# A change to a kernel

A Trainium2 kernel in Tile. Each change is traced through the code before it is run; then its result is given, and at the end why.

## The inputs

From the reference program:

~~~python
D_MODEL = 2048
BATCH = 1
SEQ = 512
DEPTH = 1
CHUNK = 64
Q_BLOCK = 128
SB_HEAD_DIM = 64
SB_WIDTH = D_MODEL // 2
SB_HEADS = SB_WIDTH // SB_HEAD_DIM
CONV_GROUP_DIM = 64
CONV_WIDTH = D_MODEL // 4
CONV_GROUPS = CONV_WIDTH // CONV_GROUP_DIM
CONV_KERNEL = 31
SG_HEAD_DIM = 128
SG_WIDTH = D_MODEL // 4
SG_HEADS = SG_WIDTH // SG_HEAD_DIM
SG_CHUNK = 128
D_MIX = SB_WIDTH + CONV_WIDTH + SG_WIDTH
D_IN_PROJ = 3 * SB_WIDTH + 2 * CONV_WIDTH + 2 * SG_WIDTH
D_FF = ((8 * D_MODEL // 3 + 255) // 256) * 256
FFN_CONV_KERNEL = 3
EPS = 1e-6
kernel_name = 'hybrid_sb_conformer_sgmlp_block'
_first_inputs = setup_inputs
_narrow_inputs = setup_inputs
~~~

The reference program's inputs, by name, type and shape:

~~~text
x: float32 [1, 512, 2048]
mix_norm: float32 [1, 2048]
w_in: float32 [1, 2048, 5120]
conv_w: float32 [1, 31, 512]
conv_b: float32 [1, 512]
conv_ln_g: float32 [1, 512]
conv_ln_b: float32 [1, 512]
sg_v_norm: float32 [1, 512]
sg_w: float32 [1, 4, 128, 128]
sg_b: float32 [1, 4, 128]
merge_norm: float32 [1, 2048]
w_out: float32 [1, 2048, 2048]
ffn_norm: float32 [1, 2048]
w_gate: float32 [1, 2048, 5632]
w_up: float32 [1, 2048, 5632]
ffn_conv_w: float32 [1, 3, 5632]
ffn_conv_b: float32 [1, 5632]
w_down: float32 [1, 5632, 2048]
final_norm: float32 [2048]
~~~

## The kernel

This version passes the check below.

~~~python
from contextlib import ExitStack
import concourse.bass as bass
import concourse.tile as tile
from concourse import mybir
from concourse.masks import make_identity
from concourse._compat import with_exitstack
F32 = mybir.dt.float32
F32R = mybir.dt.float32r
AF = mybir.ActivationFunctionType
ALU = mybir.AluOpType
P = 128
S = 512
D = 2048
KT = D // P
NT = S // P
DFF = 5632
NF = DFF // P
SBW = 1024
O_K, O_V, O_CV, O_SG = 1024, 2048, 3072, 4096
CVW = 512
SGW = 512
TAPS = 31
EPS = 1e-6
@with_exitstack
def trunk_kernel(
    ctx: ExitStack,
    tc: tile.TileContext,
    x, mix_norm, w_in, conv_w, conv_b, conv_ln_g, conv_ln_b, sg_v_norm, sg_w, sg_b,
    merge_norm, w_out, ffn_norm, w_gate, w_up, ffn_conv_w, ffn_conv_b, w_down, final_norm,
    out,
):
    nc = tc.nc
    x, out = x[0], out[0]
    w_in, w_out, w_gate, w_up, w_down = w_in[0], w_out[0], w_gate[0], w_up[0], w_down[0]
    const = ctx.enter_context(tc.tile_pool(name="const", bufs=1))
    act = ctx.enter_context(tc.tile_pool(name="act", bufs=32))
    wp = ctx.enter_context(tc.tile_pool(name="wp", bufs=3))
    sb = ctx.enter_context(tc.tile_pool(name="sb", bufs=1))
    psum = ctx.enter_context(tc.tile_pool(name="psum", bufs=1, space=bass.MemoryType.PSUM))
    NS2K = 38
    def s2k(name, dt=F32):
        return sb.tile([P, S], dt, tag="s2k", bufs=NS2K, name=name)
    def mm(name):
        return psum.tile([P, S], F32, tag="mm", bufs=4, name=name)
    def zz(name):
        return psum.tile([P, S], F32, tag="zz", bufs=4, name=name)
    def act_tile(name):
        return act.tile([P, S], F32R, tag="act", name=name)
    ident = const.tile([P, P], F32, name="ident")
    make_identity(nc, ident)
    rows_a = const.tile([64, P], F32, name="rows_a")
    for i, (v, n) in enumerate(((mix_norm, 16), (merge_norm, 16), (ffn_norm, 16))):
        nc.scalar.dma_start(out=rows_a[16 * i : 16 * i + n, :], in_=v[0].rearrange("(k p) -> k p", p=P))
    for i, v in enumerate((conv_b, conv_ln_g, conv_ln_b, sg_v_norm)):
        nc.scalar.dma_start(out=rows_a[48 + 4 * i : 52 + 4 * i, :], in_=v[0].rearrange("(k p) -> k p", p=P))
    xblk = []
    for b in range(4):
        t = [s2k(f"x_{b}_{tt}") for tt in range(NT)]
        for tt in range(NT):
            nc.sync.dma_start(out=t[tt], in_=x[tt * P : (tt + 1) * P, b * S : (b + 1) * S])
        xblk.append(t)
    rows_c = const.tile([TAPS * 4, P], F32, name="rows_c")
    nc.scalar.dma_start(out=rows_c, in_=conv_w[0].rearrange("k (c p) -> (k c) p", p=P))
    rows_f = [const.tile([2 * NF, P], F32, name=f"rows_f{i}") for i in range(2)]
    nc.scalar.dma_start(out=rows_f[0], in_=ffn_conv_w[0, 0:2].rearrange("k (c p) -> (k c) p", p=P))
    nc.scalar.dma_start(out=rows_f[1][0:NF, :], in_=ffn_conv_w[0, 2].rearrange("(c p) -> c p", p=P))
    nc.scalar.dma_start(out=rows_f[1][NF : 2 * NF, :], in_=ffn_conv_b[0].rearrange("(c p) -> c p", p=P))
    sgb = const.tile([P, SGW], F32, name="sgb")
    nc.scalar.dma_start(out=sgb, in_=sg_b[0].rearrange("h i -> (h i)").partition_broadcast(P))
    def columns(rows, n, name):
        ps = zz(f"ps_{name}")
        nc.tensor.transpose(out=ps[:, 0:n], in_=rows, identity=ident[0:n, 0:n])
        t = const.tile([P, n], F32, name=name)
        nc.vector.tensor_copy(t, ps[:, 0:n])
        return t
    cols_a = columns(rows_a, 64, "cols_a")
    def gcol(i):
        return cols_a[:, i : i + 1]
    ones_f = const.tile([P, P], F32, name="ones_f")
    nc.gpsimd.memset(ones_f, 1.0)
    ones128 = const.tile([P, P], F32, name="ones128")
    nc.gpsimd.memset(ones128, 1.0 / 128)
    ones64 = const.tile([P, P], F32, name="ones64")
    nc.gpsimd.memset(ones64, 0.0)
    nc.gpsimd.memset(ones64[0:64, 0:64], 1.0 / 64)
    nc.gpsimd.memset(ones64[64:128, 64:128], 1.0 / 64)
    tri_f = const.tile([P, P], F32, name="tri_f")
    nc.gpsimd.memset(tri_f, -1.0)
    nc.gpsimd.affine_select(
        out=tri_f, in_=tri_f, pattern=[[-1, P]], base=0, channel_multiplier=1,
        compare_op=ALU.is_ge, fill=0.0,
    )
    tri = const.tile([P, P], F32R, name="tri")
    nc.gpsimd.tensor_copy(tri, tri_f)
    negones = const.tile([P, P], F32R, name="negones")
    nc.gpsimd.tensor_scalar_mul(negones, ones_f, -1.0)
    neghalf = const.tile([P, 1], F32, name="neghalf")
    nc.gpsimd.memset(neghalf, -0.5)
    eps_t = const.tile([P, 1], F32, name="eps_t")
    nc.gpsimd.memset(eps_t, EPS)
    def rstd_cols(out_, in_, n):
        nc.gpsimd.tensor_scalar(out=out_, in0=in_, scalar1=1.0 / n, scalar2=EPS, op0=ALU.mult, op1=ALU.add)
        nc.gpsimd.tensor_tensor(out=out_, in0=out_, in1=neghalf.to_broadcast(list(out_.shape)), op=ALU.pow)
    def rstd_wide(out_, ms):
        nc.scalar.activation(out_, ms, AF.Ln, bias=eps_t)
        nc.scalar.activation(out_, out_, AF.Exp, scale=-0.5)
        t = s2k("newton")
        nc.gpsimd.tensor_tensor(out=t, in0=out_, in1=out_, op=ALU.mult)
        nc.vector.scalar_tensor_tensor(out=t, in0=ms, scalar=EPS, in1=t, op0=ALU.add, op1=ALU.mult)
        nc.gpsimd.tensor_scalar(out=t, in0=t, scalar1=-0.5, scalar2=1.5, op0=ALU.mult, op1=ALU.add)
        nc.gpsimd.tensor_tensor(out=out_, in0=out_, in1=t, op=ALU.mult)
    def split(hi, lo, src, eng_hi=None, eng_lo=None):
        if eng_hi is None:
            nc.scalar.copy(hi, src)
        else:
            eng_hi.tensor_copy(hi, src)
        (eng_lo or nc.vector).tensor_tensor(out=lo, in0=src, in1=hi.bitcast(F32), op=ALU.subtract)
    last_load = [None]
    def wchunk(src, k0, nk, c0, ncol):
        raw = wp.tile([P, nk, ncol], F32, tag="raw", bufs=3, name="w_raw")
        last_load[0] = nc.sync.dma_start(
            out=raw, in_=src[k0 * P : (k0 + nk) * P, c0 : c0 + ncol].rearrange("(k p) c -> p k c", p=P)
        )
        hi = wp.tile([P, nk, ncol], F32R, tag="whi", bufs=3, name="w_hi")
        lo = wp.tile([P, nk, ncol], F32R, tag="wlo", bufs=2, name="w_lo")
        with tc.high_priority(1500):
            split(hi, lo, raw)
        return hi, lo
    def mm3(o, lh, ll, rh, rl, first, last):
        nc.tensor.matmul(o, lhsT=lh, rhs=rh, start=first, stop=False, skip_group_check=True)
        nc.tensor.matmul(o, lhsT=lh, rhs=rl, start=False, stop=False, skip_group_check=True)
        return nc.tensor.matmul(o, lhsT=ll, rhs=rh, start=False, stop=last, skip_group_check=True)
    def proj_t(src, c0, h):
        banks = [mm("pt") for _ in range(2)]
        for kq in range(KT // 4):
            hi, lo = wchunk(src, 4 * kq, 4, c0, 256)
            for kk in range(4):
                kt = 4 * kq + kk
                for m in range(2):
                    cs = slice(m * P, (m + 1) * P)
                    mm3(banks[m], hi[:, kk, cs], lo[:, kk, cs], h[kt][0], h[kt][1], kt == 0, kt == KT - 1)
        return banks
    def proj_n(src, c0, h):
        banks = [mm("pn") for _ in range(2)]
        for kq in range(KT // 4):
            hi, lo = wchunk(src, 4 * kq, 4, c0, 256)
            for kk in range(4):
                kt = 4 * kq + kk
                for tt in range(NT):
                    ts_ = slice(tt * P, (tt + 1) * P)
                    half = (tt % 2) * 256
                    mm3(
                        banks[tt // 2][:, half : half + 256],
                        h[kt][0][:, ts_], h[kt][1][:, ts_], hi[:, kk, :], lo[:, kk, :],
                        kt == 0 and tt % 2 == 0, kt == KT - 1,
                    )
        return banks
    def token_stats(parts, name):
        rs = const.tile([P, NT], F32, name=f"rstd_{name}")
        for tt in range(NT):
            acc = const.tile([P, 4], F32, name=f"ssq_{name}{tt}")
            for b in range(4):
                junk = s2k("junk")
                nc.scalar.activation(junk, parts[b][tt], AF.Square, accum_out=acc[:, b : b + 1])
            nc.gpsimd.tensor_tensor(out=acc[:, 0:2], in0=acc[:, 0:2], in1=acc[:, 2:4], op=ALU.add)
            nc.gpsimd.tensor_tensor(out=acc[:, 0:1], in0=acc[:, 0:1], in1=acc[:, 1:2], op=ALU.add)
            rstd_cols(rs[:, tt : tt + 1], acc[:, 0:1], D)
        return rs
    def token_row(rs, name):
        ps = zz("ps_row")
        for tt in range(NT):
            dg = sb.tile([P, P], F32, tag="diag", bufs=2, name="diag")
            nc.gpsimd.tensor_scalar_mul(dg, ident, rs[:, tt : tt + 1])
            nc.tensor.matmul(ps[:, tt * P : (tt + 1) * P], lhsT=ones_f, rhs=dg, start=True, stop=True)
        r = const.tile([P, S], F32, name=f"row_{name}")
        nc.vector.tensor_copy(r, ps)
        return r
    def load_transposed(parts, b, tag_fn, g0):
        res = []
        for c in range(4):
            ps = tag_fn("ps_tr")
            for tt in range(NT):
                nc.tensor.transpose(
                    out=ps[:, tt * P : (tt + 1) * P], in_=parts[tt][:, c * P : (c + 1) * P], identity=ident
                )
            hi, lo = act_tile("hT_hi"), act_tile("hT_lo")
            g = gcol(g0 + 4 * b + c)
            nc.scalar.activation(hi, ps, AF.Copy, scale=g)
            nc.vector.scalar_tensor_tensor(
                out=lo, in0=ps, scalar=g, in1=hi.bitcast(F32), op0=ALU.mult, op1=ALU.subtract
            )
            res.append((hi, lo))
        return res
    hT = []
    for b in range(4):
        hT += load_transposed(xblk[b], b, mm if b % 2 == 0 else zz, 0)
    rstd1 = token_stats(xblk, "x")
    row1 = token_row(rstd1, "x")
    cols_c = columns(rows_c, TAPS * 4, "cols_c")
    cols_f = [columns(rows_f[i], 2 * NF, f"cols_f{i}") for i in range(2)]
    Yn = [None] * KT
    def finish(kt, Y, ones):
        sq = s2k("sq")
        nc.scalar.activation(sq, Y, AF.Square)
        ss = zz("ss")
        nc.tensor.matmul(ss, lhsT=ones, rhs=sq, start=True, stop=True)
        rstd_wide(sq, ss)
        Yn[kt] = s2k("Yn")
        nc.vector.scalar_tensor_tensor(
            out=Yn[kt], in0=Y, scalar=gcol(16 + kt), in1=sq, op0=ALU.mult, op1=ALU.mult
        )
    def conv_tile(ct, a, s):
        h = a
        nc.gpsimd.tensor_tensor(out=h, in0=a, in1=s, op=ALU.mult)
        acc = s2k("cv_acc")
        def tap(k):
            return cols_c[:, 4 * k + ct : 4 * k + ct + 1]
        nc.vector.tensor_scalar(
            out=acc, in0=h, scalar1=tap(TAPS - 1), scalar2=gcol(48 + ct), op0=ALU.mult, op1=ALU.add
        )
        for k in range(TAPS - 2, -1, -1):
            sh = TAPS - 1 - k
            nc.vector.scalar_tensor_tensor(
                out=acc[:, sh:S], in0=h[:, 0 : S - sh], scalar=tap(k), in1=acc[:, sh:S], op0=ALU.mult, op1=ALU.add
            )
        mu = zz("mu")
        nc.tensor.matmul(mu, lhsT=ones64, rhs=acc, start=True, stop=True)
        nc.vector.tensor_tensor(out=acc, in0=acc, in1=mu, op=ALU.subtract)
        sq = s2k("cv_sq")
        nc.scalar.activation(sq, acc, AF.Square)
        var = zz("var")
        nc.tensor.matmul(var, lhsT=ones64, rhs=sq, start=True, stop=True)
        rstd_wide(sq, var)
        nc.gpsimd.tensor_tensor(out=acc, in0=acc, in1=sq, op=ALU.mult)
        Y = s2k("cv_y")
        nc.scalar.activation(Y, acc, AF.Silu, bias=gcol(56 + ct), scale=gcol(52 + ct))
        finish(8 + ct, Y, ones64)
    for half in range(2):
        av = proj_t(w_in, O_CV + 256 * half, hT)
        a_sb = []
        for m in range(2):
            t = s2k("cv_a")
            nc.vector.tensor_tensor(out=t, in0=av[m], in1=row1, op=ALU.mult)
            a_sb.append(t)
        gv = proj_t(w_in, O_CV + CVW + 256 * half, hT)
        for m in range(2):
            t = s2k("cv_g")
            nc.vector.tensor_tensor(out=t, in0=gv[m], in1=row1, op=ALU.mult)
            nc.scalar.activation(t, t, AF.Sigmoid)
            conv_tile(2 * half + m, a_sb[m], t)
    def project_v(g):
        banks = proj_n(w_in, O_V + 256 * g, hT)
        tiles = []
        for tt in range(NT):
            vf = sb.tile([P, 256], F32, tag="vf", bufs=2, name="vf")
            src = banks[tt // 2][:, (tt % 2) * 256 : (tt % 2) * 256 + 256]
            nc.scalar.activation(vf, src, AF.Copy, scale=rstd1[:, tt : tt + 1])
            v = sb.tile([P, 4, 2, 64], F32R, tag="v", bufs=8, name="v")
            vfr = vf.rearrange("p (h d) -> p h d", h=4)
            nc.scalar.copy(v[:, :, 0, :], vfr)
            nc.vector.tensor_tensor(out=v[:, :, 1, :], in0=vfr, in1=v[:, :, 0, :].bitcast(F32), op=ALU.subtract)
            tiles.append(v)
        return tiles
    def project_q(g):
        banks = proj_t(w_in, 256 * g, hT)
        res = []
        for m in range(2):
            f = s2k("q_f")
            nc.vector.scalar_tensor_tensor(
                out=f, in0=banks[m], scalar=0.125, in1=row1, op0=ALU.mult, op1=ALU.mult
            )
            for i in range(2):
                a, b = slice(64 * i, 64 * i + 64), slice(64 - 64 * i, 128 - 64 * i)
                qt = s2k("qt", F32R)
                nc.scalar.copy(qt[a, :], f[a, :])
                nc.vector.tensor_tensor(out=qt[b, :], in0=f[a, :], in1=qt[a, :].bitcast(F32), op=ALU.subtract)
                res.append(qt)
        return res
    def project_k(g):
        banks = proj_t(w_in, O_K + 256 * g, hT)
        res = []
        for m in range(2):
            f = s2k("k_f")
            nc.vector.tensor_tensor(out=f, in0=banks[m], in1=row1, op=ALU.mult)
            for i in range(2):
                a, b = slice(64 * i, 64 * i + 64), slice(64 - 64 * i, 128 - 64 * i)
                k1, k2 = s2k("k1", F32R), s2k("k2", F32R)
                nc.scalar.copy(k1[a, :], f[a, :])
                nc.vector.tensor_tensor(out=k2[a, :], in0=f[a, :], in1=k1[a, :].bitcast(F32), op=ALU.subtract)
                nc.gpsimd.tensor_copy(k1[b, :], k1[a, :].bitcast(F32))
                nc.gpsimd.tensor_copy(k2[b, :], k2[a, :].bitcast(F32))
                res.append((k1, k2))
        return res
    def causal(t, c0, n):
        v = t[:, c0 : c0 + n * P].rearrange("p (n c) -> p n c", n=n)
        nc.gpsimd.affine_select(
            out=v, in_=v, pattern=[[0, n], [1, P]], base=0, channel_multiplier=-1,
            compare_op=ALU.is_gt, fill=0.0,
        )
    def attend(h, qt, k1, k2, v, ypair):
        hh = h % 2
        av = zz("av")
        sps = {}
        for bank in ("C", "B", "A"):
            z = zz("z_" + bank)
            segs = {"C": ((3, 0, 256), (2, 256, 256)), "B": ((1, 0, 128),), "A": ((0, 0, 0),)}[bank]
            lo_c, hi_c = {"C": (128, 512), "B": (0, 384), "A": (0, 512)}[bank]
            real = slice(lo_c, hi_c)
            for n, (j, c, t0) in enumerate(segs):
                ks = slice(j * P, (j + 1) * P)
                o = z[:, c : c + S - t0]
                nc.tensor.matmul(o, lhsT=k1[:, ks], rhs=qt[:, t0:S], start=n == 0, stop=False, skip_group_check=True)
                nc.tensor.matmul(o, lhsT=k2[:, ks], rhs=qt[:, t0:S], start=False, stop=False, skip_group_check=True)
            e = s2k("e")
            nc.scalar.activation(e[:, real], z[:, real], AF.Abs)
            nc.scalar.activation(e[:, real], e[:, real], AF.Exp, scale=-1.0)
            nc.scalar.activation(e[:, real], e[:, real], AF.Ln, bias=1.0)
            nc.vector.scalar_tensor_tensor(
                out=e[:, real], in0=z[:, real], scalar=0.0, in1=e[:, real], op0=ALU.max, op1=ALU.add
            )
            causal(e, lo_c, 2 if bank == "C" else 1)
            sh, sl = s2k("sp_hi", F32R), s2k("sp_lo", F32R)
            if bank == "C":
                nc.gpsimd.memset(sh[:, 0:P].bitcast(F32), 0.0)
                nc.gpsimd.memset(sl[:, 0:P].bitcast(F32), 0.0)
            split(sh[:, real], sl[:, real], e[:, real])
            for part in (sh, sl):
                for j, c, t0 in segs:
                    w = S - t0
                    nc.tensor.matmul(
                        z[:, c : c + w], lhsT=tri, rhs=part[:, c : c + w], start=False, stop=False,
                        skip_group_check=True,
                    )
            for pi in range(2):
                if bank == "C":
                    offs = ((256, 256, sh if pi == 0 else sl, 0),)
                else:
                    c3 = {"B": 128, "A": 256}[bank]
                    offs = ((c3, 256, sps["C"][pi], 0), (c3, 256, sps["C"][pi], 256))
                    if bank == "A":
                        offs += ((128, 384, sps["B"][pi], 0),)
                for c, w, src, sc in offs:
                    nc.tensor.matmul(
                        z[:, c : c + w], lhsT=negones, rhs=src[:, sc : sc + w], start=False, stop=False,
                        skip_group_check=True,
                    )
            sps[bank] = (sh, sl)
            wt = s2k("w")
            nc.scalar.activation(wt[:, real], z[:, real], AF.Exp)
            causal(wt, lo_c, 2 if bank == "C" else 1)
            wh, wl = s2k("wt_hi", F32R), s2k("wt_lo", F32R)
            if bank == "C":
                nc.gpsimd.memset(wh[:, 0:P].bitcast(F32), 0.0)
                nc.gpsimd.memset(wl[:, 0:P].bitcast(F32), 0.0)
            split(wh[:, real], wl[:, real], wt[:, real], eng_hi=nc.gpsimd)
            for pi, part in enumerate((wh, wl)):
                for n, (j, c, t0) in enumerate(segs):
                    nc.tensor.matmul(
                        av[:, t0:S], lhsT=v[j][:, h % 4].rearrange("p a d -> p (a d)"), rhs=part[:, c : c + S - t0],
                        start=bank == "C" and n == 0 and pi == 0, stop=False, skip_group_check=True,
                    )
        a, b = slice(64 * hh, 64 * hh + 64), slice(64 - 64 * hh, 128 - 64 * hh)
        nc.scalar.copy(ypair[a, :], av[b, :])
        nc.vector.tensor_tensor(out=ypair[a, :], in0=ypair[a, :], in1=av[a, :], op=ALU.add)
    def attend_group(g, q, k, v):
        for pr in range(2):
            ypair = s2k("ypair")
            for i in range(2):
                hl = 2 * pr + i
                attend(4 * g + hl, q[hl], k[hl][0], k[hl][1], v, ypair)
            finish(2 * g + pr, ypair, ones64)
    prev = None
    for g in range(4):
        v = project_v(g)
        q = project_q(g)
        k = project_k(g)
        attend_group(g, q, k, v)
    wst = const.tile([P, 4, P], F32, name="wst")
    wraw = s2k("wraw")
    nc.sync.dma_start(out=wraw.rearrange("p (h j) -> p h j", h=4), in_=sg_w[0].rearrange("h i j -> i h j"))
    ps = zz("ps_ws")
    for h in range(4):
        nc.tensor.transpose(out=ps[:, h * P : (h + 1) * P], in_=wraw[:, h * P : (h + 1) * P], identity=ident)
    nc.vector.tensor_copy(wst, ps.rearrange("p (h i) -> p h i", h=4))
    nc.gpsimd.memset(wst[64:128, :, 0:64], 0.0)
    uT = []
    for half in range(2):
        banks = proj_t(w_in, O_SG + 256 * half, hT)
        for m in range(2):
            t = s2k("sg_u")
            nc.vector.tensor_tensor(out=t, in0=banks[m], in1=row1, op=ALU.mult)
            nc.scalar.activation(t, t, AF.Gelu_apprx_tanh)
            uT.append(t)
    vn = [s2k("sg_v") for _ in range(NT)]
    for half in range(2):
        banks = proj_n(w_in, O_SG + SGW + 256 * half, hT)
        for tt in range(NT):
            dst = vn[tt][:, 256 * half : 256 * half + 256]
            src = banks[tt // 2][:, (tt % 2) * 256 : (tt % 2) * 256 + 256]
            nc.scalar.activation(dst, src, AF.Gelu_apprx_tanh, scale=rstd1[:, tt : tt + 1])
            st = sb.tile([P, 2], F32, tag="sgst", bufs=4, name="sgst")
            for i in range(2):
                junk = sb.tile([P, P], F32, tag="sgj", bufs=2, name="sgj")
                nc.scalar.activation(junk, dst[:, i * P : (i + 1) * P], AF.Square, accum_out=st[:, i : i + 1])
            rstd_cols(st, st, P)
            for i in range(2):
                sl = dst[:, i * P : (i + 1) * P]
                nc.gpsimd.tensor_scalar_mul(sl, sl, st[:, i : i + 1])
        for i in range(2):
            h = 2 * half + i
            mx = zz("mixed")
            for n in range(NT):
                nc.tensor.matmul(
                    mx[:, n * P : (n + 1) * P], lhsT=vn[n][:, h * P : (h + 1) * P], rhs=wst[:, h, :],
                    start=True, stop=True,
                )
            Y = s2k("sg_y")
            nc.vector.scalar_tensor_tensor(
                out=Y.rearrange("p (n i) -> p n i", n=NT), in0=mx.rearrange("p (n i) -> p n i", n=NT),
                scalar=gcol(60 + h), in1=sgb[:, None, h * P : (h + 1) * P].to_broadcast([P, NT, P]),
                op0=ALU.mult, op1=ALU.add,
            )
            nc.gpsimd.tensor_tensor(out=Y, in0=Y, in1=uT[h], op=ALU.mult)
            finish(12 + h, Y, ones128)
    order = list(range(8, 12)) + list(range(0, 8)) + list(range(12, 16))
    yT = {}
    for kt in order:
        hi, lo = act_tile("yT_hi"), act_tile("yT_lo")
        split(hi, lo, Yn[kt])
        yT[kt] = (hi, lo)
    x1 = [[None] * NT for _ in range(4)]
    hT2 = []
    for nb in range(4):
        tag_fn = mm if nb % 2 == 0 else zz
        banks = [tag_fn("po") for _ in range(NT)]
        for tt in range(NT):
            x1[nb][tt] = s2k("x1")
            with tc.issue_after(last_load[0].ins):
                nc.sync.dma_start(out=x1[nb][tt], in_=x[tt * P : (tt + 1) * P, nb * S : (nb + 1) * S])
        for kp in range(KT // 2):
            kts = order[2 * kp : 2 * kp + 2]
            hi, lo = wchunk(w_out, kts[0], 2, nb * S, S)
            for kk, kt in enumerate(kts):
                first, last = kp == 0 and kk == 0, kp == KT // 2 - 1 and kk == 1
                for tt in range(NT):
                    ts_ = slice(tt * P, (tt + 1) * P)
                    end = mm3(banks[tt], yT[kt][0][:, ts_], yT[kt][1][:, ts_], hi[:, kk, :], lo[:, kk, :], first, last)
        for tt in range(NT):
            nc.vector.tensor_tensor(out=x1[nb][tt], in0=x1[nb][tt], in1=banks[tt], op=ALU.add)
    with tc.issue_after(end.ins):
        for nb in range(4):
            hT2 += load_transposed(x1[nb], nb, mm if nb % 2 == 0 else zz, 32)
    rstd2 = token_stats(x1, "x1")
    row2 = token_row(rstd2, "x1")
    def down(nf0, tT, nb):
        banks = [zz("pd") for _ in range(NT)]
        for fp in range(2):
            hi, lo = wchunk(w_down, nf0 + 2 * fp, 2, nb * S, S)
            for kk in range(2):
                f = 2 * fp + kk
                for tt in range(NT):
                    ts_ = slice(tt * P, (tt + 1) * P)
                    mm3(banks[tt], tT[f][0][:, ts_], tT[f][1][:, ts_], hi[:, kk, :], lo[:, kk, :], f == 0, f == 3)
        for tt in range(NT):
            nc.vector.tensor_tensor(out=x1[nb][tt], in0=x1[nb][tt], in1=banks[tt], op=ALU.add)
    def fcol(k, f):
        return cols_f[k // 2][:, (k % 2) * NF + f : (k % 2) * NF + f + 1]
    prev = None
    for g in range(NF // 4):
        cur = []
        for half in range(2):
            f0 = 4 * g + 2 * half
            gate = proj_t(w_gate, f0 * P, hT2)
            sil = []
            for m in range(2):
                f = f0 + m
                gs = s2k("ff_g")
                nc.vector.tensor_tensor(out=gs, in0=gate[m], in1=row2, op=ALU.mult)
                c = s2k("ff_c")
                nc.scalar.activation(c, gs, AF.Identity, bias=fcol(3, f), scale=fcol(2, f))
                for k in (1, 0):
                    sh = 2 - k
                    nc.vector.scalar_tensor_tensor(
                        out=c[:, sh:S], in0=gs[:, 0 : S - sh], scalar=fcol(k, f), in1=c[:, sh:S],
                        op0=ALU.mult, op1=ALU.add,
                    )
                nc.scalar.activation(c, c, AF.Silu)
                sil.append(c)
            if prev is not None:
                down(4 * g - 4, prev, 2 * half)
            up = proj_t(w_up, f0 * P, hT2)
            for m in range(2):
                t = s2k("ff_t")
                nc.vector.tensor_tensor(out=t, in0=up[m], in1=row2, op=ALU.mult)
                nc.gpsimd.tensor_tensor(out=t, in0=t, in1=sil[m], op=ALU.mult)
                th, tl = s2k("t_hi", F32R), s2k("t_lo", F32R)
                split(th, tl, t)
                cur.append((th, tl))
            if prev is not None:
                down(4 * g - 4, prev, 2 * half + 1)
        prev = cur
    for nb in range(4):
        down(NF - 4, prev, nb)
    fin = [s2k("fin") for _ in range(4)]
    for nb in range(4):
        nc.sync.dma_start(out=fin[nb], in_=final_norm[nb * S : (nb + 1) * S].partition_broadcast(P))
    rstd3 = token_stats(x1, "o")
    for tt in range(NT):
        for nb in range(4):
            o = x1[nb][tt]
            nc.vector.scalar_tensor_tensor(
                out=o, in0=o, scalar=rstd3[:, tt : tt + 1], in1=fin[nb], op0=ALU.mult, op1=ALU.mult
            )
            nc.sync.dma_start(out=out[tt * P : (tt + 1) * P, nb * S : (nb + 1) * S], in_=o)
_INS = ['x', 'mix_norm', 'w_in', 'conv_w', 'conv_b', 'conv_ln_g', 'conv_ln_b', 'sg_v_norm', 'sg_w', 'sg_b',
        'merge_norm', 'w_out', 'ffn_norm', 'w_gate', 'w_up', 'ffn_conv_w', 'ffn_conv_b', 'w_down', 'final_norm']
_OUTS = [((1, 512, 2048), 'float32')]
def kernel(**inputs):
    import numpy as _np
    import concourse.bacc as _bacc
    import concourse.tile as _tile
    from concourse import mybir as _mybir
    from concourse.bass_utils import run_bass_kernel_spmd as _run
    nc = _bacc.Bacc("TRN2", target_bir_lowering=False, num_devices=1)
    arrays, args = {}, []
    for name in _INS:
        a = _np.ascontiguousarray(inputs[name])
        arrays[f"in_{name}_dram"] = a
        args.append(nc.dram_tensor(f"in_{name}_dram", a.shape, _mybir.dt.from_np(a.dtype), kind="ExternalInput").ap())
    for i, (shape, dtype) in enumerate(_OUTS):
        dt = _mybir.dt.from_np(_np.dtype(dtype))
        args.append(nc.dram_tensor(f"out_{i}_dram", shape, dt, kind="ExternalOutput").ap())
    with _tile.TileContext(nc) as tc:
        trunk_kernel(tc, *args)
    r = _run(nc, [arrays], core_ids=[0])
    got = tuple(r.results[0][f"out_{i}_dram"] for i in range(len(_OUTS)))
    return got[0]
~~~

## The check

Each version is built for the chip and then run in the instruction-level simulator with its race detector on. The run must end, and the outputs must be finite and agree with the reference within bounds. A version can fail by a data race, a semaphore race, a deadlock, NaN or inf, wrong values, a read of memory that it has not written, or a refusal by the build. The simulator fills memory that was never written with NaN and refuses most reads of bytes that still belong to an earlier tile. Tile gives a tile its slot at its first write; tiles of one tag take their slots in the order in which the code first writes them, while other ready work may be reordered; a deadlock over slots is found when the kernel is built.

## Change 1, to the kernel above

~~~diff
--- before.py
+++ after.py
@@ -1,3 +1,4 @@
+import math
 from contextlib import ExitStack
 import concourse.bass as bass
 import concourse.tile as tile
@@ -21,6 +22,7 @@
 SGW = 512
 TAPS = 31
 EPS = 1e-6
+GELU_C = math.sqrt(2.0 / math.pi)
 @with_exitstack
 def trunk_kernel(
     ctx: ExitStack,
@@ -37,7 +39,7 @@
     wp = ctx.enter_context(tc.tile_pool(name="wp", bufs=3))
     sb = ctx.enter_context(tc.tile_pool(name="sb", bufs=1))
     psum = ctx.enter_context(tc.tile_pool(name="psum", bufs=1, space=bass.MemoryType.PSUM))
-    NS2K = 38
+    NS2K = 37
     def s2k(name, dt=F32):
         return sb.tile([P, S], dt, tag="s2k", bufs=NS2K, name=name)
     def mm(name):
@@ -46,6 +48,7 @@
         return psum.tile([P, S], F32, tag="zz", bufs=4, name=name)
     def act_tile(name):
         return act.tile([P, S], F32R, tag="act", name=name)
+    nc.scalar.preload_act_table_set("natural_log_exp_and_others")
     ident = const.tile([P, P], F32, name="ident")
     make_identity(nc, ident)
     rows_a = const.tile([64, P], F32, name="rows_a")
@@ -84,7 +87,7 @@
     nc.gpsimd.memset(ones64, 0.0)
     nc.gpsimd.memset(ones64[0:64, 0:64], 1.0 / 64)
     nc.gpsimd.memset(ones64[64:128, 64:128], 1.0 / 64)
-    tri_f = const.tile([P, P], F32, name="tri_f")
+    tri_f = s2k("tri_f")[:, 0:P]
     nc.gpsimd.memset(tri_f, -1.0)
     nc.gpsimd.affine_select(
         out=tri_f, in_=tri_f, pattern=[[-1, P]], base=0, channel_multiplier=1,
@@ -92,6 +95,17 @@
     )
     tri = const.tile([P, P], F32R, name="tri")
     nc.gpsimd.tensor_copy(tri, tri_f)
+    mask_f = s2k("mask_f")[:, 0 : 3 * P]
+    nc.gpsimd.memset(mask_f, 0.0)
+    nc.gpsimd.affine_select(
+        out=mask_f[:, 0 : 2 * P].rearrange("p (n c) -> p n c", n=2),
+        in_=mask_f[:, 0 : 2 * P].rearrange("p (n c) -> p n c", n=2),
+        pattern=[[0, 2], [1, P]], base=0, channel_multiplier=-1, compare_op=ALU.is_gt, fill=-1e30,
+    )
+    mask = const.tile([P, 3 * P], F32R, name="mask")
+    nc.gpsimd.tensor_copy(mask, mask_f)
+    ident_r = const.tile([P, P], F32R, name="ident_r")
+    nc.gpsimd.tensor_copy(ident_r, ident)
     negones = const.tile([P, P], F32R, name="negones")
     nc.gpsimd.tensor_scalar_mul(negones, ones_f, -1.0)
     neghalf = const.tile([P, 1], F32, name="neghalf")
@@ -116,6 +130,19 @@
             eng_hi.tensor_copy(hi, src)
         (eng_lo or nc.vector).tensor_tensor(out=lo, in0=src, in1=hi.bitcast(F32), op=ALU.subtract)
     last_load = [None]
+    def pool_copy(out_, in_):
+        nc.gpsimd.tensor_scalar(out=out_, in0=in_, scalar1=1.0, scalar2=None, op0=ALU.mult)
+    def logistic(t, arg, scale=1.0):
+        nc.gpsimd.tensor_scalar(out=t, in0=arg, scalar1=-80.0 / scale, scalar2=None, op0=ALU.max)
+        nc.scalar.activation(t, t, AF.Exp, scale=-scale)
+        nc.gpsimd.tensor_scalar(out=t, in0=t, scalar1=1.0, scalar2=None, op0=ALU.add)
+        nc.vector.reciprocal(t, t)
+    def gelu(x_, t):
+        nc.scalar.activation(t, x_, AF.Square)
+        nc.gpsimd.tensor_scalar(out=t, in0=t, scalar1=0.044715, scalar2=1.0, op0=ALU.mult, op1=ALU.add)
+        nc.gpsimd.tensor_tensor(out=t, in0=t, in1=x_, op=ALU.mult)
+        logistic(t, t, 2.0 * GELU_C)
+        nc.gpsimd.tensor_tensor(out=x_, in0=x_, in1=t, op=ALU.mult)
     def wchunk(src, k0, nk, c0, ncol):
         raw = wp.tile([P, nk, ncol], F32, tag="raw", bufs=3, name="w_raw")
         last_load[0] = nc.sync.dma_start(
@@ -232,8 +259,10 @@
         nc.tensor.matmul(var, lhsT=ones64, rhs=sq, start=True, stop=True)
         rstd_wide(sq, var)
         nc.gpsimd.tensor_tensor(out=acc, in0=acc, in1=sq, op=ALU.mult)
+        nc.scalar.activation(acc, acc, AF.Identity, bias=gcol(56 + ct), scale=gcol(52 + ct))
         Y = s2k("cv_y")
-        nc.scalar.activation(Y, acc, AF.Silu, bias=gcol(56 + ct), scale=gcol(52 + ct))
+        logistic(Y, acc)
+        nc.gpsimd.tensor_tensor(out=Y, in0=Y, in1=acc, op=ALU.mult)
         finish(8 + ct, Y, ones64)
     for half in range(2):
         av = proj_t(w_in, O_CV + 256 * half, hT)
@@ -246,7 +275,7 @@
         for m in range(2):
             t = s2k("cv_g")
             nc.vector.tensor_tensor(out=t, in0=gv[m], in1=row1, op=ALU.mult)
-            nc.scalar.activation(t, t, AF.Sigmoid)
+            logistic(t, t)
             conv_tile(2 * half + m, a_sb[m], t)
     def project_v(g):
         banks = proj_n(w_in, O_V + 256 * g, hT)
@@ -287,16 +316,10 @@
                 k1, k2 = s2k("k1", F32R), s2k("k2", F32R)
                 nc.scalar.copy(k1[a, :], f[a, :])
                 nc.vector.tensor_tensor(out=k2[a, :], in0=f[a, :], in1=k1[a, :].bitcast(F32), op=ALU.subtract)
-                nc.gpsimd.tensor_copy(k1[b, :], k1[a, :].bitcast(F32))
-                nc.gpsimd.tensor_copy(k2[b, :], k2[a, :].bitcast(F32))
+                pool_copy(k1[b, :], k1[a, :].bitcast(F32))
+                pool_copy(k2[b, :], k2[a, :].bitcast(F32))
                 res.append((k1, k2))
         return res
-    def causal(t, c0, n):
-        v = t[:, c0 : c0 + n * P].rearrange("p (n c) -> p n c", n=n)
-        nc.gpsimd.affine_select(
-            out=v, in_=v, pattern=[[0, n], [1, P]], base=0, channel_multiplier=-1,
-            compare_op=ALU.is_gt, fill=0.0,
-        )
     def attend(h, qt, k1, k2, v, ypair):
         hh = h % 2
         av = zz("av")
@@ -311,6 +334,10 @@
                 o = z[:, c : c + S - t0]
                 nc.tensor.matmul(o, lhsT=k1[:, ks], rhs=qt[:, t0:S], start=n == 0, stop=False, skip_group_check=True)
                 nc.tensor.matmul(o, lhsT=k2[:, ks], rhs=qt[:, t0:S], start=False, stop=False, skip_group_check=True)
+            mk = mask[:, 0:256] if bank == "C" else mask[:, 128:384]
+            nc.tensor.matmul(
+                z[:, lo_c : lo_c + 256], lhsT=ident_r, rhs=mk, start=False, stop=False, skip_group_check=True
+            )
             e = s2k("e")
             nc.scalar.activation(e[:, real], z[:, real], AF.Abs)
             nc.scalar.activation(e[:, real], e[:, real], AF.Exp, scale=-1.0)
@@ -318,7 +345,6 @@
             nc.vector.scalar_tensor_tensor(
                 out=e[:, real], in0=z[:, real], scalar=0.0, in1=e[:, real], op0=ALU.max, op1=ALU.add
             )
-            causal(e, lo_c, 2 if bank == "C" else 1)
             sh, sl = s2k("sp_hi", F32R), s2k("sp_lo", F32R)
             if bank == "C":
                 nc.gpsimd.memset(sh[:, 0:P].bitcast(F32), 0.0)
@@ -347,12 +373,11 @@
             sps[bank] = (sh, sl)
             wt = s2k("w")
             nc.scalar.activation(wt[:, real], z[:, real], AF.Exp)
-            causal(wt, lo_c, 2 if bank == "C" else 1)
             wh, wl = s2k("wt_hi", F32R), s2k("wt_lo", F32R)
             if bank == "C":
                 nc.gpsimd.memset(wh[:, 0:P].bitcast(F32), 0.0)
                 nc.gpsimd.memset(wl[:, 0:P].bitcast(F32), 0.0)
-            split(wh[:, real], wl[:, real], wt[:, real], eng_hi=nc.gpsimd)
+            split(wh[:, real], wl[:, real], wt[:, real], eng_hi=nc.vector)
             for pi, part in enumerate((wh, wl)):
                 for n, (j, c, t0) in enumerate(segs):
                     nc.tensor.matmul(
@@ -389,7 +414,7 @@
         for m in range(2):
             t = s2k("sg_u")
             nc.vector.tensor_tensor(out=t, in0=banks[m], in1=row1, op=ALU.mult)
-            nc.scalar.activation(t, t, AF.Gelu_apprx_tanh)
+            gelu(t, s2k("gelu"))
             uT.append(t)
     vn = [s2k("sg_v") for _ in range(NT)]
     for half in range(2):
@@ -397,7 +422,8 @@
         for tt in range(NT):
             dst = vn[tt][:, 256 * half : 256 * half + 256]
             src = banks[tt // 2][:, (tt % 2) * 256 : (tt % 2) * 256 + 256]
-            nc.scalar.activation(dst, src, AF.Gelu_apprx_tanh, scale=rstd1[:, tt : tt + 1])
+            nc.scalar.activation(dst, src, AF.Copy, scale=rstd1[:, tt : tt + 1])
+            gelu(dst, s2k("gelu")[:, 0:256])
             st = sb.tile([P, 2], F32, tag="sgst", bufs=4, name="sgst")
             for i in range(2):
                 junk = sb.tile([P, P], F32, tag="sgj", bufs=2, name="sgj")
~~~

### Trace

1. The hunks, in order.
- `import math`, `GELU_C`: host constants.
- `NS2K` 38 to 37: tag `s2k` loses one 2 KiB slot.
- `preload_act_table_set`: one ScalarE table load.
- `tri_f` moves from `const` to an `s2k` slot.
- `mask_f` (`s2k`), `mask` [128,384] F32R, `ident_r` [128,128] F32R in `const`.
- Helpers `pool_copy`, `logistic`, `gelu`.
- `conv_tile` Silu and `cv_g` Sigmoid become `logistic`.
- `k1[b]`, `k2[b]` copies become GpSimd `tensor_scalar`.
- `causal` removed; a mask matmul accumulates into `z` (tag `zz`).
- `wh` copy moves from GpSimd to VectorE.
- Both Gelu activations become `gelu` with an `s2k` scratch.

2. SBUF bytes per partition. Removed: one `s2k` slot 2048, `tri_f` 512. Added: `mask` 1536, `ident_r` 512. Net is -512 bytes, so space shrinks.

3. Does `s2k` fit in 37 slots? Each phase is counted by what must be live together.
- Start: 16 `x` tiles, `tri_f`, `mask_f`, `junk`. Both new tiles are released after their `tensor_copy`. Under 20.
- Attention, g=3, pr=1: `Yn[8..11]` and `Yn[0..6]` are 11; at most 4 `qt` and 8 `k` tiles, fewer by then; `ypair` 1; inside `attend`, C and B `sp` pairs 4, the A pair 2, `e`, `wt`, `wh`, `wl` 4. At g=3, pr=0: 10 + 12 + 1 + 10 = 33 as an upper bound. `project_k` needs 10 + 4 + 8 + `k_f` = 23.
- SG phase: 12 `Yn`, 4 `uT`, 4 `vn`, `gelu` scratch, `sg_y`, `sq`, `newton`, new `Yn`: about 26.
- Output projection: the `Yn` tiles are released by the splits into `act`, whose 32 slots free once the last `proj_n` has read `hT`. Then 16 `x1` plus `junk`.
- FFN: 16 `x1`; `prev` 8. Half 0: 2 `ff_c`, `ff_g` transient; then `ff_t`, and 4 `cur` tiles. Half 1: 16 + 8 + 4 + 2 `sil` = 30. The m=0 trip adds `t`, `th`, `tl` (33, or 32 once `sil[0]` is read by the GpSimd multiply), and `t` is then freed. The m=1 trip: 16 + 8 + 6 + `sil[1]` + `t` = 32, then `th`, `tl` gives 33 to 34.
- End: 16 + 8 + 4 `fin` + `junk` = 29.
The peak is about 34, below 37. `fin` DMAs are written after all FFN `s2k` tiles in tag order, so they cannot take slots early.

4. Contents of `mask`. The `affine_select` keeps the input 0 where `c - p > 0` and fills -1e30 elsewhere, on two blocks of 128 columns. Columns 256:384 keep the `memset` 0. So `mask` is tri, tri, zero, all 384 columns written before `tensor_copy(mask, mask_f)`. The predicate equals that of the removed `causal`: key partition p is kept only for query column c > p. `tri_f` is written in columns 0:128 and read only there.

5. Placement of the mask in `z`.
- C: `lo_c`=128, target `z[:,128:384]`, `mk = mask[:,0:256]`. Segment j=3 at c=0 holds queries 256..511 in columns 0:256, so 128:256 is queries 384..511, the diagonal of keys 384..511. Segment j=2 at c=256 holds queries 256..511, so 256:384 is its diagonal. Both receive tri.
- B: `z[:,0:256]`, `mask[:,128:384]`: tri on queries 128..255 against keys 128..255, zero on 128:256.
- A: `z[:,0:256]`: tri on 0:128, zero on 128:256.
These are the blocks that `causal(e, lo_c, n)` covered.

6. Does the `start=False` mask matmul add or overwrite? The Trainium skill, PSUM — Partial Sum Buffer, states that a first matmul clears the bits of the bank, any matmul write sets them on its columns, and a later one adds where they are set. In C, n=0 with `start=True` writes 0:256 on 128 partitions; n=1 overwrites 256:512 and sets those bits. In B columns 0:384 and in A 0:512 are written. Every mask column is set, so the value is added. `ident_r.T @ mk` gives `mk`; 0 times -1e30 is finite. Both operands are F32R SBUF tiles, and `tri` is produced by the same kind of GpSimd copy. The mask matmul precedes the ScalarE `Abs` read, a dependency Tile tracks on tile `z`.

7. Values with z near -1e30. `Abs` gives 1e30, `Exp(scale=-1)` gives 0, `Ln(bias=1)` gives 0, and `max(z,0)+0` gives 0. So `e` is 0 where masked, as the removed `causal(e)` made it. `tri` and `negones` matmuls add finite sums; z stays near -1e30, and `Exp` gives `wt` = 0. The removed `causal` calls were in-place writes between a producer and `split`; the producer-to-`split` dependency on `e` and `wt` remains. Columns 0:128 of bank C lie outside `real` and the `memset` lines on `sh`, `sl`, `wh`, `wl` stay.

8. `logistic`. `max(arg, -80/scale)`, then `Exp(scale=-scale)` is at most e^80, about 5.5e34, finite in fp32. Plus 1 and `nc.vector.reciprocal` give the sigmoid. For large positive arguments the result is 1. Its GpSimd inputs are `t`, `acc` and the `gelu` scratch, all SBUF; `gv[m]` in PSUM is read only by VectorE. In `conv_tile`, `acc` becomes `scale*acc+bias` in place, `Y` is first written by the `max` from `acc`, and `Y*acc` is silu of the same argument.

9. `gelu`. `t = x^2`, `t = 0.044715t + 1`, `t = t*x` gives x + 0.044715x^3. Since 0.5(1 + tanh u) = sigmoid(2u), scale `2*GELU_C` is right, and `x_ *= t` completes it. The scratch is first written by `Square`; for `dst` only columns 0:256 are written and read. `dst` is written by the ScalarE `Copy` with `rstd1` scale from PSUM before `gelu` reads it. For tt=0..3, half 0 then 1, each touches its own 256 columns of `vn[tt]`.

10. `pool_copy`. Input `k1[a]` at partition 0 or 64, output `k1[b]` at the other half, multiply by 1.0, F32R output. The partitions are those of the replaced copy, `negones` shows a GpSimd scalar multiply into F32R, and the values were already rounded to F32R. Whether the builder checks `tensor_scalar` across partitions differently, the Trainium skill does not say.

11. `eng_hi=nc.vector`: VectorE writes `wh`, then reads it for `wl`. That same-engine read-after-write needs a semaphore, which Tile generates. Both inputs start at partition 0.

12. Table preload. The Trainium skill, ScalarE: Activation LUTs, lists `natural_log_exp_and_others` as a set, and says the compiler places loads where needed; the FFN `AF.Silu` still gets one. The builder's lines for this call are not printed.

13. Weighing. No fault is certain on any schedule. Open possibilities, in order met: a refusal of the preload call or of the cross-partition `pool_copy`, then a slot deadlock, which the count of 34 against 37 argues against. The riskiest new access is the mask matmul into `z[:, lo_c : lo_c + 256]`, closed by the preceding `k1`/`k2` matmuls that set its bits. The forecast is a pass.

Verdict before the run: it passes the check (chance of passing: 72 in 100).

### Result

The version passed the check.

## Why change 1 passed

A near version produced NaN or inf:

~~~text
NonfiniteError: dt.float32@gelu_5058_set:[[512, 128], [1, 512]]_acted has 23 nonfinite elements, 0.03509521484375%
~~~

From that version to this one (the hunks that bear on the fault; 7 others are left out):

~~~diff
--- before.py
+++ after.py
@@ -123,5 +134,6 @@
         nc.gpsimd.tensor_scalar(out=out_, in0=in_, scalar1=1.0, scalar2=None, op0=ALU.mult)
     def logistic(t, arg, scale=1.0):
-        nc.scalar.activation(t, arg, AF.Exp, scale=-scale)
+        nc.gpsimd.tensor_scalar(out=t, in0=arg, scalar1=-80.0 / scale, scalar2=None, op0=ALU.max)
+        nc.scalar.activation(t, t, AF.Exp, scale=-scale)
         nc.gpsimd.tensor_scalar(out=t, in0=t, scalar1=1.0, scalar2=None, op0=ALU.add)
         nc.vector.reciprocal(t, t)
~~~

The place most open to failure was `logistic`, which replaces the table functions with an explicit `Exp` written to SBUF. The line that keeps it right is `nc.gpsimd.tensor_scalar(out=t, in0=arg, scalar1=-80.0 / scale, scalar2=None, op0=ALU.max)`. It bounds the exponent at 80, and e^80 is about 5.5e34, below the fp32 limit of about e^88.7.

The near version ran `nc.scalar.activation(t, arg, AF.Exp, scale=-scale)` unclamped. In `gelu` the scale is `2.0 * GELU_C`, about 1.596, and the argument is x + 0.044715x^3. The result overflows once that argument is below about -55.6, which is x near -10.1. The clamp stops it at -50.1.

The message names `gelu_5058`, with 23 nonfinite elements of 128 × 512 = 65536. The 512 columns fit `gelu(t, s2k("gelu"))` on `sg_u`, not the 256-column call. The instruction is not named; the activations that write this scratch are `Square` and `Exp`, and the lines that differ bound only the `Exp`.

The deciding rule comes from the message: a nonfinite activation result stops the run, even though `+ 1.0` and `reciprocal` would likely turn inf into 0. That path on the chip was not run. The bound itself comes from the code. Clamped elements get a sigmoid near 1.8e-35 in place of a smaller one, so no meaningful term is lost. The original kernel used `AF.Gelu_apprx_tanh` and wrote no such intermediate.

The trace in hindsight. Step 8 decided it: it bounded `Exp` at e^80 through the `max` line. Step 13 named the mask matmul as the riskiest access, while the one failure shown lies at the clamp; step 9 never worked out that the cubic argument would overflow an unclamped `Exp` near x = -10.1. Steps 10 and 12 rested on builder lines that are not printed. The result settles their doubts for the build and the simulator: the preload call and the cross-partition `pool_copy` were accepted. It also settles that 37 `s2k` slots build without deadlock, in line with the count of 34. Chip behaviour of `pool_copy` was not run.

To carry over. When a Sigmoid, Silu or Gelu activation is rebuilt from `Exp` and a reciprocal, compute the largest value of `-scale * arg` for every caller, including a cubic argument, and check that a clamp keeps it below about 88.7 before the `Exp`.
